# A change to a kernel

A Trainium2 kernel in raw Bass. Each change is traced through the code before it is run; then its result is given, and at the end why.

## The inputs

From the reference program:

~~~python
D_MODEL = 2048
BATCH = 1
SEQ = 256
DEPTH = 2
N_MIXERS = 2
HGRN_EXPAND = 128
HGRN_HEADS = D_MODEL // HGRN_EXPAND
HGRN_F_DIM = HGRN_HEADS * HGRN_EXPAND
HGRN_I_DIM = D_MODEL
HGRN_HEAD_I = HGRN_I_DIM // HGRN_HEADS
CHUNK = 64
CONV_WIDTH = 3
D_FF = 5632
EPS = 1e-6
N_HGRN = (DEPTH + 1) // 2
N_SC = DEPTH // 2
kernel_name = "hgrn2_shortconv_interleaved_trunk"
_drawn_inputs = setup_inputs
def setup_inputs(seed: int = 0) -> dict:
    key = jax.random.key(seed)
    ks = jax.random.split(key, 16)
    f32 = jnp.float32
    def w(k, shape, fan_in):
        return jax.random.normal(k, shape, f32) * (fan_in ** -0.5)
    def gain(k, shape):
        return 1.0 + 0.02 * jax.random.normal(k, shape, f32)
    return {
        "x": jax.random.normal(ks[0], (BATCH, SEQ, D_MODEL), f32),
        "norm_mix": gain(ks[1], (DEPTH, D_MODEL)),
        "norm_ffn": gain(ks[2], (DEPTH, D_MODEL)),
        "hgrn_w_in": w(ks[3], (N_HGRN, D_MODEL, 2 * HGRN_F_DIM + 2 * HGRN_I_DIM), D_MODEL),
        "hgrn_lb_table": 0.1 * jax.random.normal(ks[4], (DEPTH + 1, HGRN_F_DIM), f32),
        "hgrn_out_norm": gain(ks[5], (N_HGRN, HGRN_I_DIM)),
        "hgrn_w_out": w(ks[6], (N_HGRN, HGRN_I_DIM, D_MODEL), HGRN_I_DIM),
        "sc_w_in": w(ks[7], (N_SC, D_MODEL, 3 * D_MODEL), D_MODEL),
        "sc_conv": w(ks[8], (N_SC, CONV_WIDTH, D_MODEL), CONV_WIDTH),
        "sc_w_out": w(ks[9], (N_SC, D_MODEL, D_MODEL), D_MODEL),
        "ffn_w_up": w(ks[10], (DEPTH, D_MODEL, 2 * D_FF), D_MODEL),
        "ffn_conv": w(ks[11], (DEPTH, CONV_WIDTH, 2 * D_FF), CONV_WIDTH),
        "ffn_w_down": w(ks[12], (DEPTH, D_FF, D_MODEL), D_FF),
        "final_norm": gain(ks[13], (D_MODEL,)),
    }
def setup_inputs(seed=0):
    import zlib
    import numpy as np
    out = dict(_drawn_inputs(seed))
    spreads = {}
    factors = {'hgrn_lb_table': 7.612, 'hgrn_out_norm': 3.49, 'final_norm': 7.726, 'norm_ffn': 5.137}
    for name, (base, spread) in spreads.items():
        noise = np.random.default_rng([zlib.crc32(name.encode()), seed]).standard_normal(out[name].shape)
        drawn = base * np.exp(spread * noise) if base else spread * noise
        out[name] = __import__('jax').numpy.asarray(drawn.astype(out[name].dtype))
    for name, factor in factors.items():
        out[name] = (out[name] * factor).astype(out[name].dtype)
    return out
~~~

## The kernel

This version passes the check below. Parts that the changes do not touch are left out, as marked.

~~~python
from contextlib import ExitStack
import concourse.bass as bass
from concourse import mybir
F32 = mybir.dt.float32
F32R = mybir.dt.float32r
U8 = mybir.dt.uint8
ALU = mybir.AluOpType
ACT = mybir.ActivationFunctionType
P = 128
D = 2048
T = 256
FF = 5632
TAPS = 3
EPS = 1e-6
DT = D // P
FT = FF // P
HEADS = 16
TG = 4
GC = TG * P
KC = 2
KW = 4
TW = 2
GW = TW * P
RING = 4
STAGES = 2
SETS = 2
# ... lines 27 to 35 left out
class Phase:
    def __init__(self, before, n, groups, k_tiles, scales=0, corrects=True, parts=2, wide_group=None):
        self.n, self.groups, self.cpg, self.parts = n, groups, k_tiles // KC, parts
        self.cpi, self.api = groups * self.cpg, groups * parts
        self.wide_group = wide_group
        wide_parts = 0 if wide_group is None else parts
        self.scales, self.corrections = scales, self.api - wide_parts if corrects else 0
        self.c0 = before.c0 + before.n * before.cpi if before else 0
        self.a0 = before.a0 + before.n * before.api if before else 0
        self.scaled0 = before.scaled0 + before.n * before.scales if before else 0
        self.corr0 = before.corr0 + before.n * before.corrections if before else 0
        assert self.cpi % RING == 0 and self.c0 % RING == 0 and self.api % SETS == 0
    def wide(self, g):
        return self.parts == 1 or g == self.wide_group
    def steps(self, first, g):
        if self.wide(g):
            order = [(0, k) for k in range(self.cpg)]
# ... lines 53 to 59 stand in the diff
            order = [(part, k) for part in range(2) for k in range(self.cpg // 2)]
        last = self.cpg // (1 if self.wide(g) else self.parts) - 1
        return [(part, k, k == 0, k == last) for part, k in order]
    def runs(self, first, g, end):
        single = self.parts == 1 or self is HGRN_IN and first and g == 0
        paired = 0 if single else self.cpg - RUN if self is HGRN_OUT and first and g == 0 else end
        return [range(k, k + RUN) for k in range(0, paired, RUN)] + [range(k, k + 1) for k in range(paired, end)]
V_GROUP = 2
# ... lines 68 to 84 stand in the diff
S_RS_HGRN = 0
WARM = 16
S_HGRN = S_RS_HGRN + 1
LEVEL, OUTPUT = range(2)
PLAN = [(3, LEVEL, 0), (5, LEVEL, 1), (6, LEVEL, 2), (8, LEVEL, 3), (10, LEVEL, 4),
        (12, LEVEL, 5), (13, LEVEL, 6), (14, LEVEL, -1), (15, LEVEL, 7), (17, OUTPUT, 0)]
# ... lines 91 to 97 stand in the diff
S_RS_OUT = S_HGRN + HGRN_STAGES * HGRN_IN.n
S_RS_UP0 = S_RS_OUT + 1
S_DOWN = S_RS_UP0 + 1
# ... lines 101 to 108 stand in the diff
    if end > 2:
        with e.Fori(1, end) as i:
            body(i, False)
    elif end == 2:
        body(1, False)
    if peel_last:
        body(phase.n - 1, False)
def trunk(nc, x, parameters, hgrn_w_in, hgrn_w_out, sc_w_in, sc_w_out, ffn_w_up, ffn_w_down, final_norm, identity,
          level_masks, out):
    with ExitStack() as ctx:
        def sb(name, shape, dt=F32):
            return ctx.enter_context(nc.sbuf_tensor(name, shape, dt))
        def sem(name):
            return ctx.enter_context(nc.semaphore(name))
        with nc.sbuf_tensor("act", [P, FT, 2, T], F32R) as act:
            pass
        act_low = sb("act_low", [P, DT, 2, T], F32R)
        scratch_at = ExitStack()
        def scratch(name, shape, dt=F32):
            return scratch_at.enter_context(nc.sbuf_tensor(name, shape, dt))
        fpre = scratch("fpre", [P, TG, T])
        suf = scratch("suf", [P, TG, T])
        qh = scratch("qh", [P, TG, T])
        kh = scratch("kh", [P, TG, T])
        ql = scratch("ql", [P, 2, TG, P])
        kl = scratch("kl", [P, 2, TG, P])
        vt = scratch("vt", [P, TG, 2, P])
        a_diag = scratch("a_diag", [P, TG, 2, P])
        a_off = scratch("a_off", [P, TG, P])
        x_mirror = scratch("x_mirror", [P, DT, 2, P], F32R)
# ... lines 139 to 144 stand in the diff
        h_tok = scratch("h_tok", [P, T // P, D])
        final_w = scratch("final_w", [P, D])
        scratch_at.close()
        xn = sb("xn", [P, DT, 2, T], F32R)
        raw = sb("raw", [P, RING, KW, GW])
        w_parts = sb("w_parts", [P, RING, KW, 2, GW], F32R)
        corr = sb("corr", [P, TW, T])
        pad = sb("pad", [P, TG, T + TAPS - 1])
        ta = sb("ta", [P, TG, T])
        tb = sb("tb", [P, TG, T])
        sq_acc = sb("sq_acc", [P, 2, T])
        std = sb("std", [P, T + 2])
        rs = sb("rs", [P, T + 2])
        sq_tok = sb("sq_tok", [P, DT // TG, T // P])
# ... lines 159 to 167 left out
        acc = ctx.enter_context(nc.psum_tensor("acc", [P, SETS, TW, 2 * T], F32))
        side = ctx.enter_context(nc.psum_tensor("side", [P, STAGES, TG * T], F32))
        w_loaded = [sem(f"w_loaded{n}") for n in range(RING)]
# ... lines 171 to 174 left out
        x_loaded = [sem(f"x_loaded{n}") for n in range(DT // TG)]
# ... lines 176 to 180 left out
        hi_used = sem("hi_used")
        lo_used = sem("lo_used")
        acc_free = sem("acc_free")
        corr_ready = sem("corr_ready")
        scaled_ready = sem("scaled_ready")
# ... lines 186 to 202 left out
        mirror_ready = sem("mirror_ready")
        act_ready = sem("act_ready")
        var_ready = sem("var_ready")
        std_ready = sem("std_ready")
        gate_sig = sem("gate_sig")
        conv_ready = sem("conv_ready")
        silu_ready = sem("silu_ready")
        qk_ready = sem("qk_ready")
        product_ready = sem("product_ready")
        product_hi_ready = sem("product_hi_ready")
# ... lines 213 to 218 stand in the diff
        sq_tok_ready = sem("sq_tok_ready")
        first_block_done = sem("first_block_done")
        y_ready = sem("y_ready")
        y_scale = sem("y_scale")
        y_tok_ready = sem("y_tok_ready")
        y_last_ready = sem("y_last_ready")
        y_scaled = sem("y_scaled")
        y_stored = sem("y_stored")
# ... lines 227 to 237 stand in the diff
        def at(i, per, first):
            return i * per + first
        def rows_of(wide, w, k, part, col):
            if wide:
                return w[k * KC * P:(k + 1) * KC * P, bass.ds(col, GC)].rearrange("(k p) n -> p k n", p=P)
            return w[k * KW * P:(k + 1) * KW * P, bass.ds(col + part * GW, GW)].rearrange("(k p) n -> p k n", p=P)
        def raw_slot(wide, c):
            if wide:
                return raw[:, c % RING].rearrange("p a n -> p (a n)").rearrange("p (k n) -> p k n", k=KC)
            return raw[:, c % RING]
        @block.sync
        def _(sp):
            def move_h(m, a, q):
                src = turned_to[m % 2][a * QUARTER:(a + 1) * QUARTER].rearrange("p (b q n) -> p b q n", q=4, n=P)
# ... lines 252 to 262 stand in the diff
                                load_late_parameters()
                            sp.wait_ge(lo_ready, at(i, phase.cpi, c + 1))
                            sp.sem_inc(loads_begun, 1)
                            if first and phase is DOWN1:
                                for m, begin in enumerate(MOVE_H_AT):
                                    step = g * phase.cpg + kk - begin
                                    if step == 0:
                                        sp.wait_ge(h_turned, m + 1)
                                    if 0 <= step < 8:
                                        for q in range(step % 2 * 2, step % 2 * 2 + 2):
                                            move_h(m, step // 2, q)
                            if first and c == 0:
                                load_first(rows_of(phase.wide(g), w, k, part, column(i, g)))
                                continue
                            sp.dma_start(raw_slot(phase.wide(g), c), rows_of(phase.wide(g), w, k, part, column(i, g))) \
                                .then_inc(w_loaded[c % RING], 16)
                loop(sp, phase, body)
            def load_x(g):
                sp.dma_start(h[:, g * TG:(g + 1) * TG, :], x[:, g * TG:(g + 1) * TG, :]).then_inc(x_loaded[g], 16)
            def load_late_parameters():
                sp.dma_start(par[:, SC_CONV:], parameters[:, SC_CONV:]).then_inc(conv_par_loaded, 16)
                sp.dma_start(masks[:], level_masks).then_inc(masks_loaded, 16)
                sp.dma_start(ident[:], identity).then_inc(ident_loaded, 16)
            def load_first(rows):
                sp.dma_start(raw[:, 0, 0:KW // 2], rows[:, 0:KW // 2]).then_inc(first_rows_loaded, 16)
                sp.dma_start(raw[:, 0, KW // 2:], rows[:, KW // 2:]).then_inc(w_loaded[0], 16)
# ... lines 289 to 300 stand in the diff
                sp.dma_start(y[:, b, 2 * GC:3 * GC], y_tok[:, b, 2 * GC:3 * GC]).then_inc(y_stored, 16)
                sp.wait_ge(y_last_ready, b + 1)
                sp.dma_start(y[:, b, 3 * GC:], y_tok[:, b, 3 * GC:]).then_inc(y_stored, 16)
            sp.wait_ge(y_stored, 16 * 4 * (T // P))
        @block.gpsimd
        def _(pool):
            for t in (ones, sq_acc, pad):
                nc.gpsimd.memset(t[:], 1.0 if t is ones else 0.0).then_inc(inits, 1)
            nc.gpsimd.memset(sum_ones[:].bitcast(F32), 1.0).then_inc(inits, 1)
            nc.gpsimd.memset(a_diag[:], 0.0).then_inc(inits, 1)
        @block.scalar
        def _(act_e):
            act_e.dma_start(par[:, 0:SC_CONV], parameters[:, 0:SC_CONV]).then_inc(par_loaded, 16)
            act_e.dma_start(h[:, TW:TG, :], x[:, TW:TG, :]).then_inc(x_loaded[0], 16)
            def split(i, phase, c):
                act_e.wait_ge(w_loaded[c % RING], at(i, 4 * phase.cpi, 16 * (c // RING + 1)))
                act_e.wait_ge(hi_used, at(i, phase.cpi, c + 1))
                nc.scalar.activation(w_parts[:, c % RING, :, 0, :], raw[:, c % RING], ACT.Copy).then_inc(hi_ready, 1)
            def correction(i, phase, g, part, c):
                act_e.wait_ge(lo_used, at(i, phase.cpi, c + 1 + RING))
                a = g * phase.parts + part
                act_e.wait_ge(acc_free, at(i, phase.api, phase.a0 + a + SETS))
                nc.scalar.activation(corr[:], acc[:, a % SETS, :, T:], ACT.Copy).then_inc(corr_ready, 1)
            def values(i, b, c):
                if b == 0:
                    act_e.wait_ge(first_values_done, at(i, 1, 1))
                else:
                    act_e.wait_ge(lo_used, at(i, HGRN_IN.cpi, c + 1 + RING))
                nc.scalar.activation(vt[:, :, b, :], acc[:, b, 0, :].rearrange("p (j d) -> p j d", j=TG), ACT.Copy,
                                     scale=rs[:, T + b:T + b + 1]).then_inc(acc_free, 1)
            def phase_of(phase, pieces, peel_last=False, ahead=None):
                def body(i, first):
                    for g in range(phase.groups):
                        for kk, (part, _, _, ends) in enumerate(phase.steps(first, g)):
                            if ahead:
                                ahead(i, g, kk)
                            c = phase.c0 + g * phase.cpg + kk
                            last = isinstance(i, int) and i * phase.cpi + c + RING >= CHUNKS
                            if ends and g == phase.wide_group:
                                values(i, 0, c)
                            if not last:
                                split(i, phase, c + RING)
                            if ends and g == phase.wide_group:
                                values(i, 1, c)
                            elif ends and phase.corrections:
                                correction(i, phase, g, part, c)
                            pieces(i, first, g, kk)
                loop(act_e, phase, body, peel_last)
            def input_high_parts(g):
                act_e.wait_ge(x_loaded[g], 16)
                for part in range(TG // TW):
                    high_parts(g * TG + part * TW, NORM_MIX, TW).then_inc(input_hi_ready, 1)
            def root(n, width=T):
                act_e.wait_ge(var_ready, n + 1)
# ... lines 355 to 360 left out
            def residual(i, r, part, tile, weight):
                act_e.wait_ge(h_ready, at(i, 4, r + part + 1))
# ... lines 363 to 365 left out
            def residual_phase(phase, r0, weight, rs_n=None, carry=None):
                def pieces(i, first, g, kk):
                    if carry and first:
                        carry(g, kk)
                    if rs_n is not None and first and (g, kk) == (0, RS_AT):
                        root(rs_n)
                    part, _, _, ends = phase.steps(first, g)[kk]
                    tile = i * (2 * TG) + g * TG
                    if rs_n is not None and kk == phase.cpg - 1:
                        for part in range(phase.parts):
                            residual(i, r0 + g * phase.parts, part, tile, weight)
                    elif rs_n is None and ends:
                        residual(i, r0 + g * phase.parts, part, tile, weight)
                phase_of(phase, pieces)
            def up_phase(phase, n, rs_n):
# ... lines 381 to 389 stand in the diff
            act_e.wait_ge(par_loaded, 16)
            act_e.wait_ge(first_x_loaded, 16)
            high_parts(0, NORM_MIX, TW).then_inc(input_hi_ready, 1)
            act_e.wait_ge(first_rows_loaded, 16)
            act_e.wait_ge(hi_used, 1)
            nc.scalar.activation(w_parts[:, 0, 0:KW // 2, 0, :], raw[:, 0, 0:KW // 2], ACT.Copy).then_inc(first_rows_ready, 1)
            act_e.wait_ge(x_loaded[0], 16)
            high_parts(TW, NORM_MIX, TW).then_inc(input_hi_ready, 1)
            act_e.wait_ge(w_loaded[0], 16)
            nc.scalar.activation(w_parts[:, 0, KW // 2:, 0, :], raw[:, 0, KW // 2:], ACT.Copy).then_inc(hi_ready, 1)
            for c in range(1, RING):
# ... lines 401 to 403 left out
                if c == BOUND_AT:
                    act_e.wait_ge(lb_max_ready, 1)
                    nc.scalar.activation(lb_exp[:], lb_exp[:], ACT.Exp).then_inc(lb_exp_ready, 1)
            def output_steps(i, g, kk):
                if (g, kk) == (0, 0):
                    act_e.wait_ge(scaled_ready, at(i, HGRN_IN.scales, 3))
                    nc.scalar.activation(tb[:], ta[:], ACT.Sigmoid).then_inc(gate_sig, 1)
                if (g, kk) == (0, 3):
                    s = S_HGRN + HGRN_STAGES - 1
                    act_e.wait_ge(act_ready, at(i, 1, 1))
                    nc.scalar.activation(qh[:], side[:, s % STAGES].rearrange("p (j t) -> p j t", j=TG), ACT.Square) \
                        .then_inc(sq_ready, 1)
            def hgrn(i, first, g, kk):
                if first and g == 0 and kk in X_LATE:
                    input_high_parts(X_LATE[kk])
                if first and g == 0 and kk in SQUARES_AT:
                    n = SQUARES_AT.index(kk)
                    if n >= 2:
                        act_e.wait_ge(sq_sum, n - 1)
# ... lines 423 to 426 left out
                if first and g == 1 and kk % 2 == 1:
                    tiles = slice(kk // 2 * TG, (kk // 2 + 1) * TG)
                    act_e.wait_ge(xn_ready, (kk // 2 + 1) * 2)
# ... lines 430 to 433 left out
            def gates_and_products(i, g, kk):
                if (g, kk) in ((1, 0), (2, 0)):
                    act_e.wait_ge(scaled_ready, at(i, HGRN_IN.scales, g))
                    nc.scalar.activation(tb[:], ta[:], ACT.Sigmoid).then_inc(gate_sig, 1)
                n = (g - V_GROUP) * HGRN_IN.cpg + kk
                if n == PAIR_SPLIT:
                    act_e.wait_ge(product_ready, at(i, 2, 1))
                    nc.scalar.activation(pair_parts[:, 0], kl[:, 0].rearrange("p j t -> p (j t)"), ACT.Copy) \
                        .then_inc(product_hi_ready, 1)
                if n == OWN_HIGH:
                    act_e.wait_ge(product_ready, at(i, 2, 2))
# ... lines 445 to 452 left out
            def down(i, first, g, kk):
# ... lines 454 to 458 left out
                act_e.wait_ge(lo_used, DOWN0.c0 + (n + 1) * DOWN0.cpg + RING)
                if n:
                    act_e.wait_ge(stage_done, S_DOWN + n)
                for b in range(T // P):
                    o = nc.scalar.activation(sums[:, b], acc[:, (DOWN0.a0 + n) % SETS, b, :], ACT.Copy)
                o.then_inc(acc_free, 1)
# ... lines 465 to 473 left out
            def final(i, first, g, kk):
                if first and (g, kk) == (0, 0):
                    act_e.wait_ge(lo_used, DOWN1.c0 + RING)
                    act_e.dma_start(final_w[:], final_norm.partition_broadcast(P)).then_inc(final_w_loaded, 16)
# ... lines 478 to 484 left out
            def squares(n, b):
                act_e.wait_ge(sum_ready, n * (T // P) + b + 1)
# ... lines 487 to 489 left out
            def finish(b):
                act_e.wait_ge(var_ready, 6 + b)
                nc.scalar.activation(std[:, b:b + 1], std[:, b:b + 1], ACT.Sqrt).then_inc(std_ready, 1)
                act_e.wait_ge(y_ready, 2 * (T // P))
                act_e.wait_ge(y_scale, b + 1)
                for n in range(2):
                    y = y_tok[:, b, n * GC:(n + 1) * GC]
                    nc.scalar.activation(y, y, ACT.Copy, scale=rs[:, b:b + 1]).then_inc(y_scaled, 1)
                for n in range(2):
                    act_e.wait_ge(y_scaled, 2 * b + n + 1)
                    act_e.dma_start(out[0].rearrange("(b p) n -> p b n", p=P)[:, b, n * GC:(n + 1) * GC],
                                    y_tok[:, b, n * GC:(n + 1) * GC]).then_inc(y_stored, 16)
            phase_of(DOWN1, final, peel_last=True)
        @block.vector
        def _(dve):
# ... lines 505 to 515 left out
            def phase_of(phase, pieces, peel_last=False, ahead=None, into=None):
                def body(i, first):
                    links[2] = 0
                    for g in range(phase.groups):
                        for kk, (part, _, _, ends) in enumerate(phase.steps(first, g)):
                            c = phase.c0 + g * phase.cpg + kk
                            last = isinstance(i, int) and i * phase.cpi + c + RING >= CHUNKS
                            if ahead:
                                ahead(i, first, g, kk)
                            early = first and phase is HGRN_IN and g == 0
                            if early and ends:
                                corrected(i, phase, g, part, into(g))
                            if not last:
                                split(i, phase, c + RING)
                            if ends and phase.corrections and not early and g != phase.wide_group:
                                corrected(i, phase, g, part, into(g))
                            pieces(i, first, g, kk)
                    if first:
                        links[1] = links[2]
                    assert links[1] == links[2]
                links[1] = 0
                loop(dve, phase, body, peel_last)
                links[0] += phase.n * links[1]
                links[1] = links[2] = 0
            def split(i, phase, c):
                dve.wait_ge(hi_ready, at(i, phase.cpi, c + 1))
                dve.wait_ge(lo_used, at(i, phase.cpi, c + 1))
                v.tensor_tensor(w_parts[:, c % RING, :, 1, :], raw[:, c % RING],
                                w_parts[:, c % RING, :, 0, :].bitcast(F32), ALU.subtract).then_inc(lo_ready, 1)
# ... lines 545 to 549 left out
            def rms(n, stage, width=T):
# ... lines 551 to 555 left out
                v.sem_inc(stage_free, 1)
                dve.wait_ge(std_ready, n + 1)
                then(v.reciprocal(rs[:, 0:width], std[:, 0:width]))
            def corrected(i, phase, g, part, dst):
# ... lines 560 to 562 left out
                v.tensor_tensor(dst[:, part * TW:(part + 1) * TW, :], acc[:, a % SETS, :, 0:T], corr[:], ALU.add) \
                    .then_inc(acc_free, 1)
            def await_corrected(i, phase, g):
                dve.wait_ge(acc_free, at(i, phase.api, phase.a0 + (g + 1) * phase.parts + SETS))
            def scaled(i, phase, g, n, dst):
                await_corrected(i, phase, g)
                v.tensor_tensor(dst, dst, rs[:, None, 0:T].to_broadcast([P, TG, T]), ALU.mult) \
                    .then_inc(scaled_ready, 1)
            def await_scaled(i, phase, n):
                dve.wait_ge(scaled_ready, at(i, phase.scales, phase.scaled0 + n + 1))
# ... lines 573 to 586 left out
            def split_act(i, tile, src):
                dst = act[:, bass.ds(tile, TG), :, :]
                link(v.tensor_copy(dst[:, :, 0, :], src), i)
                v.tensor_tensor(dst[:, :, 1, :], src, dst[:, :, 0, :].bitcast(F32), ALU.subtract).then_inc(act_ready, 1)
            late = [0, 0]
            carried = []
# ... lines 593 to 609 left out
            def residual_phase(phase, r0, sq0, weight, rs_n=None, rs_stage=None, ahead=None):
                carry = carried.pop() if carried else None
                def pieces(i, first, g, kk):
# ... lines 613 to 621 left out
                    if rs_n is not None and kk == phase.cpg - 1:
                        await_corrected(i, phase, g)
                        link(v.tensor_tensor(tb[:], tb[:], rs[:, None, 0:T].to_broadcast([P, TG, T]), ALU.mult), i)
                        for part in range(phase.parts):
                            dst = h[:, bass.ds(tile + part * TW, TW), :]
                            v.tensor_tensor(dst, dst, tb[:, part * TW:(part + 1) * TW, :], ALU.add).then_inc(h_ready, 1)
                        for part in range(phase.parts):
                            dve.wait_ge(h_ready, at(i, 4, r + part + 1))
                            normed(i, phase, r, sq, part, tile, weight)
                    elif rs_n is None and ends:
                        a = g * phase.parts + part
                        c = phase.c0 + g * phase.cpg + kk
                        dst = h[:, bass.ds(tile + part * TW, TW), :]
                        dve.wait_ge(lo_used, at(i, phase.cpi, c + 1 + RING))
                        link(v.tensor_tensor(dst, dst, acc[:, a % SETS, :, 0:T], ALU.add), i)
                        v.tensor_tensor(dst, dst, acc[:, a % SETS, :, T:], ALU.add).then_inc(h_ready, 1)
                        dve.wait_ge(h_ready, at(i, 4, r + part + 1))
# ... lines 639 to 687 stand in the diff
                then(v.tensor_tensor(lb_max[:], lb_max[:], table[:, 2], ALU.max))
                v.tensor_tensor(lb_exp[:], table, lb_max[:, None, :].to_broadcast([P, 3, HEADS]), ALU.subtract) \
                    .then_inc(lb_max_ready, 1)
            def lower_bound_rest():
                dve.wait_ge(lb_exp_ready, 1)
                then(v.tensor_tensor(lb_max[:], lb_exp[:, 0], lb_exp[:, 1], ALU.add))
                then(v.tensor_tensor(lb_max[:], lb_max[:], lb_exp[:, 2], ALU.add))
                then(v.reciprocal(lb_max[:], lb_max[:]))
                then(v.tensor_tensor(lb[:], lb_exp[:, 0], lb_max[:], ALU.mult))
                then(v.tensor_scalar(one_less_lb[:], lb[:], -1.0, 1.0, ALU.mult, ALU.add))
            v.sem_inc(lo_ready, RING)
            v.sem_inc(acc_free, SETS)
            v.sem_inc(stage_free, STAGES)
# ... lines 701 to 718 left out
            def level_operands(i, m):
# ... lines 720 to 724 left out
                if n == 1:
                    link(v.tensor_tensor(q_to, halves(qh[:], n)[:, :, 1], pre[:, :, 1], ALU.mult), i)
                    v.tensor_tensor(kl[:, buf].rearrange("p j (w n) -> p (j w) n", n=n), q_to, halves(kh[:], n)[:, :, 0],
                                    ALU.mult).then_inc(product_ready, 1)
# ... lines 729 to 732 left out
                if n == P:
                    v.tensor_tensor(kl[:, buf], kh[:, :, 0:P], suf[:, :, 0:P], ALU.mult).then_inc(qk_ready, 1)
# ... lines 735 to 772 left out
            def late_link(i, ins):
                late[1] += 1
                ins.then_inc(late_chain, 1)
                dve.wait_ge(late_chain, at(i, late_links, late[1]))
            def output_steps(i, g, kk):
                if g:
                    return
                if kk == 0:
                    late[1] = 0
                    dve.wait_ge(stage_done, at(i, HGRN_STAGES, S_HGRN + HGRN_STAGES - 1))
                    v.sem_inc(stage_seen, 1)
# ... lines 784 to 787 left out
                if kk == 2:
# ... lines 789 to 797 left out
                    dst = act[:, bass.ds(i * TG, TG), :, :]
                    v.tensor_tensor(dst[:, :, 1, :], tb[:], dst[:, :, 0, :].bitcast(F32), ALU.subtract) \
                        .then_inc(act_ready, 1)
            def output_sums(i, g, kk):
# ... lines 802 to 804 left out
                v.sem_inc(stage_free, 1)
# ... lines 806 to 812 left out
            def hgrn(i, first, g, kk):
# ... lines 814 to 816 left out
                if first and g == 0 and kk in SQUARES_AT:
# ... lines 818 to 822 left out
                    if n_sq == DT // TG - 1:
                        v.sem_inc(sq_sum, 1)
# ... lines 825 to 827 left out
                    else:
                        v.sem_inc(sq_sum, 1)
# ... lines 830 to 846 left out
                if n == OWN_PRODUCT:
                    v.tensor_tensor(tb[:], qh[:], kh[:], ALU.mult).then_inc(product_ready, 1)
            def levels(i, first, g, kk):
# ... lines 850 to 853 left out
                if n == 0:
                    dve.wait_ge(gate_sig, at(i, 3, 2))
                    v.scalar_tensor_tensor(out=qh[:], in0=ta[:], scalar=float(P) ** -0.5, in1=tb[:],
                                           op0=ALU.mult, op1=ALU.mult).then_inc(qk_ready, 1)
# ... lines 858 to 864 left out
                for stage in done:
                    dve.wait_ge(stage_done, at(i, HGRN_STAGES, S_HGRN + stage + 1))
                    v.sem_inc(stage_seen, 1)
# ... lines 868 to 888 left out
            def turned_residual(n):
                s, r = S_DOWN + n, 8 + n * (TG // TW)
                dve.wait_ge(stage_done, s + 1)
                for part in range(TG // TW):
                    dst = h[:, n * TG + part * TW:n * TG + (part + 1) * TW, :]
# ... lines 894 to 896 left out
                v.sem_inc(stage_free, 1)
# ... lines 898 to 934 left out
            def final(i, first, g, kk):
# ... lines 936 to 939 left out
                if first and g * DOWN1.cpg + kk in TURN_H_AT:
                    m = TURN_H_AT.index(g * DOWN1.cpg + kk)
                    if m == 1:
                        dve.wait_ge(act_ready, 2 * (DT // TG) + UP0.n + UP1.n)
                    if m >= 2:
                        dve.wait_ge(h_moved[m % 2], 16 * 16)
                    v.transpose(turned_to[m % 2],
                                h[:, m * TG:(m + 1) * TG, :].rearrange("p j (b n) -> p b j n", n=QUARTER)).then_inc(h_turned, 1)
# ... lines 948 to 958 left out
                dve.wait_ge(hi_used, DOWN1.c0 + (n + 1) * DOWN1.cpg + RING)
                if n == 2:
                    for moved in h_moved:
                        dve.wait_ge(moved, 16 * 16 * 2)
# ... lines 963 to 966 left out
                for b in range(T // P):
                    dve.wait_ge(sum_ready, n * (T // P) + b + 1)
                    if b == T // P - 1:
                        v.sem_inc(acc_free, 1)
# ... lines 971 to 977 left out
            def finish(n, g, b, cols):
                if b == 0:
                    dve.wait_ge(first_block_done, 1)
                else:
                    dve.wait_ge(hi_used, CHUNKS + RING)
                v.tensor_tensor(features(y_tok[:, b, cols]), by_feature(h_tok[:, b, cols]),
                                features(acc[:, g % SETS, b, :]), ALU.add).then_inc(sum_ready, 1)
                dve.wait_ge(sq_tok_ready, n * (T // P) + b + 1)
                v.scalar_tensor_tensor(out=std[:, b:b + 1], in0=sq_tok[:, n, b:b + 1], scalar=1.0 / D,
                                       in1=sq_part[:, b:b + 1], op0=ALU.mult, op1=ALU.add).then_inc(var_ready, 1)
                dve.wait_ge(std_ready, 6 + b)
                v.reciprocal(rs[:, b:b + 1], std[:, b:b + 1]).then_inc(y_scale, 1)
# ... lines 990 to 992 left out
                v.tensor_scalar(y, y, rs[:, b:b + 1], None, ALU.mult).then_inc(y_tok_ready, 1)
                v.scalar_tensor_tensor(out=y_tok[:, b, cols], in0=y_tok[:, b, cols], scalar=rs[:, b:b + 1],
                                       in1=final_w[:, cols], op0=ALU.mult, op1=ALU.mult).then_inc(y_last_ready, 1)
            phase_of(DOWN1, final, True)
        @block.tensor
        def _(pe):
# ... lines 999 to 1017 left out
            def feature_highs(to, c, src, k, begin, second_half=None):
# ... lines 1019 to 1026 left out
                o.then_inc(hi_used, 1)
            def feature_lows(to, c, src, k, end):
# ... lines 1029 to 1033 left out
                o.then_inc(lo_used, 1)
# ... lines 1035 to 1049 left out
            def value_run(i, first, src, chunks, between):
                for b in range(T // P):
                    for c, k, begin, end in chunks:
                        if begin:
                            pe.wait_ge(acc_free, at(i, HGRN_IN.api, V_GROUP * HGRN_IN.parts + b + 1))
                        if b == 0:
                            pe.wait_ge(hi_ready, at(i, HGRN_IN.cpi, c + 1))
# ... lines 1057 to 1059 left out
                        if b:
                            high.then_inc(hi_used, 1)
                            value_lows(c, b, src, k, end).then_inc(lo_used, 1)
                            between(c)
                    if b == 0:
                        for c, k, begin, end in chunks:
                            pe.wait_ge(lo_ready, at(i, HGRN_IN.cpi, c + 1 + RING))
# ... lines 1067 to 1081 left out
            def last_chunks(to, c0, src, steps):
                for b in range(T // P):
                    for n, (_, k, begin, end) in enumerate(steps):
                        if b == 0:
                            pe.wait_ge(hi_ready, c0 + n + 1)
                            pe.wait_ge(lo_ready, c0 + n + 1 + RING)
                        low, high = wide_tokens(to, c0 + n, src, k, begin, end, [b])
                        if b:
                            low.then_inc(lo_used, 1)
                            high.then_inc(hi_used, 1)
# ... lines 1092 to 1096 left out
            def phase_of(phase, src, ready, ready0, per=1, rs=None, pieces=None, carry=None, rs_at=(0, RS_AT)):
# ... lines 1098 to 1104 left out
                def body(i, first):
                    for g in range(phase.groups):
# ... lines 1107 to 1109 left out
                        for run in phase.runs(first, g, phase.cpg - RING * ends_here):
                            if g == phase.wide_group:
                                c0 = phase.c0 + g * phase.cpg
# ... lines 1113 to 1116 left out
                            for kk in run:
# ... lines 1118 to 1120 left out
                                if begin:
                                    pe.wait_ge(acc_free, at(i, phase.api, phase.a0 + a + 1))
# ... lines 1123 to 1131 left out
                                if not halves:
                                    pe.wait_ge(hi_ready, at(i, phase.cpi, c + 1))
                                to = acc[:, a % SETS]
                                if phase.parts == 1:
                                    pe.wait_ge(lo_ready, at(i, phase.cpi, c + 1 + RING))
                                    low, high = wide_tokens(to, c, src, k, begin, end)
                                    low.then_inc(lo_used, 1)
                                    high.then_inc(hi_used, 1)
# ... lines 1140 to 1147 left out
                            for c, to, k, end in chunks:
                                pe.wait_ge(lo_ready, at(i, phase.cpi, c + 1 + RING))
# ... lines 1150 to 1154 left out
            pe.sem_inc(hi_used, RING)
            pe.sem_inc(lo_used, RING)
# ... lines 1157 to 1159 left out
            def output(i, g, kk):
                if (g, kk) != (0, 1):
                    return
                pe.wait_ge(acc_free, at(i, HGRN_IN.api, (V_GROUP + 1) * HGRN_IN.parts + SETS))
# ... lines 1164 to 1173 left out
            def hgrn(i, first, g, kk):
# ... lines 1175 to 1177 left out
                for s, (after, what, m) in enumerate(PLAN):
                    if n != after or what == OUTPUT:
                        continue
                    if what == LEVEL:
                        if m < 1:
                            parts, halves = (own_parts, 2) if m < 0 else (pair_parts, 1)
# ... lines 1184 to 1216 left out
def kernel(**inputs):
# ... lines 1218 to 1231 left out
    args = [nc.dram_tensor(k, a.shape, mybir.dt.from_np(a.dtype), kind="ExternalInput").ap() for k, a in arrays.items()]
    args.append(nc.dram_tensor("out", (1, T, D), F32, kind="ExternalOutput").ap())
    trunk(nc, *args)
    return run_bass_kernel_spmd(nc, [arrays], core_ids=[0]).results[0]["out"]
~~~

## The check

Each version is built for the chip and then run in the instruction-level simulator with its race detector on. The run must end, and the outputs must be finite and agree with the reference within bounds. A version can fail by a data race, a semaphore race, a deadlock, NaN or inf, wrong values, a read of memory that it has not written, or a refusal by the build. The simulator fills memory that was never written with NaN and refuses most reads of bytes that still belong to an earlier tile. The race detector takes semaphore waits and drains, with what follows from them, as order. Queue order serves between TensorE's matmuls and transposes, except in the row-tile case below; on another engine it does not order a compute instruction's write after an earlier compute instruction's read, whatever the distance. It also counts as data races, when nothing orders them, two engines on one PSUM bank and 32-partition quadrant, reads included; two matmuls from different row tiles of one tiling mode into one bank and quadrant; and two Pool instructions in which different Q7 cores both read or both write the same 16 partitions, the cores being counted from each operand's start partition. A wait on an engine's compute instruction covers its earlier compute instructions. Most reads of SBUF or PSUM bytes last written under another tensor's name are refused, padding included.

## Change 1, to the kernel above

~~~diff
--- before.py
+++ after.py
@@ -53,7 +53,7 @@
         elif first and g == 0 and self is HGRN_OUT:
             order = [(0, 0), (0, 1), (1, 0), (1, 1), (0, 2), (1, 2), (0, 3), (1, 3)]
         elif first and g == 0 and self is HGRN_IN:
-            order = [(part, k) for k in range(self.cpg // 2) for part in range(2)]
+            order = [(0, 0), (1, 0), (0, 1), (1, 1), (0, 2), (0, 3), (1, 2), (1, 3)]
         elif first and g == 0 and self.cpg == 8:
             order = [(0, 0), (0, 1), (1, 0), (0, 2), (1, 1), (0, 3), (1, 2), (1, 3)]
         else:
@@ -68,17 +68,17 @@
 PAIR_SPLIT, OWN_PRODUCT, OWN_HIGH, OWN_LOW = 1, 9, 10, 12
 HGRN_IN = Phase(None, 4, 4, DT, scales=3, wide_group=V_GROUP)
 HGRN_OUT = Phase(HGRN_IN, 2, 2, DT)
-UP0 = Phase(HGRN_OUT, 11, 2, DT, scales=2)
+UP0 = Phase(HGRN_OUT, 11, 2, DT, scales=2, corrects=False, parts=1)
 DOWN0 = Phase(UP0, 2, 2, FT, corrects=False, parts=1)
 SC_IN = Phase(DOWN0, 2, 6, DT, scales=6)
 SC_OUT = Phase(SC_IN, 2, 2, DT, corrects=False)
-UP1 = Phase(SC_OUT, 11, 2, DT, scales=2)
+UP1 = Phase(SC_OUT, 11, 2, DT, scales=2, corrects=False, parts=1)
 DOWN1 = Phase(UP1, 2, 2, FT, corrects=False, parts=1)
 CHUNKS = DOWN1.c0 + DOWN1.n * DOWN1.cpi
-X_LOADED_BEFORE = {2: 1, 4: 2, 6: 3}
+X_LOADED_BEFORE = {2: 1, 4: 2, 5: 3}
 LATE_PARAMETERS_BEFORE = 7
 X_BEFORE_SPLIT = {0: 0, 2: 1}
-X_LATE = {0: 2, 2: 3}
+X_LATE = {0: 2, 1: 3}
 BOUND_AT = 1
 SQUARES_AT = [1, 3, 4, 5]
 SQUARES_BY = [4, 8, 16, 24, 32]
@@ -91,7 +91,7 @@
 LEAD = 2
 TAKE_FIRST_AT = 13
 FOLD_AT = 3
-FOLD_OUT_AT = 5
+FOLD_OUT_AT = 4
 HGRN_STAGES = len(PLAN)
 RS_AT = 6
 LATE_RS_AT = 8
@@ -101,8 +101,10 @@
 S_RS_SC = S_DOWN + DT // TG
 S_RS_UP1, S_H = S_RS_SC + 1, S_RS_SC + 2
 QUARTER = P // 4
-TURN_H_AT = [3, 6, 17, 24]
-MOVE_H_AT = [12, 20, 28, 36]
+TURN_H_AT = [7, 11, 19, 26]
+MOVE_H_AT = [16, 22, 28, 36]
+MOVES = 16
+SCALED_AT, CONV_AT, SILU_AT, PRODUCT_AT, SPLIT_HIGH_AT, SPLIT_LOW_AT = 3, (4, 5), 6, 6, 8, 9
 def loop(e, phase, body, peel_last=False):
     body(0, True)
     end = phase.n - peel_last
@@ -139,6 +141,10 @@
         sq_mirror = scratch("sq_mirror", [P, P])
         sum_ones = scratch("sum_ones", [P, P], F32R)
         pair_parts = scratch("pair_parts", [P, 2, TG * P], F32R)
+        scratch_at.close()
+        scratch("under_turned", [P, (FT - DT - TG) * 2 * T])
+        turned = scratch("turned", [P, T // P, 4, P])
+        moved = scratch("moved", [P, T // P, 4, P])
         scratch_at.close()
         act_high = sb("act_high", [P, FT - DT, 2, T], F32R)
         h = sb("h", [P, DT, T])
@@ -213,6 +219,8 @@
         product_parts_ready = sem("product_parts_ready")
         first_values_done = sem("first_values_done")
         final_w_loaded = sem("final_w_loaded")
+        turned_ready = sem("turned_ready")
+        moved_in = sem("moved_in")
         h_turned = sem("h_turned")
         h_moved = [sem(f"h_moved{n}") for n in range(2)]
         sum_ready = sem("sum_ready")
@@ -227,11 +235,15 @@
         sums = tb[:].rearrange("p j t -> p (j t)").rearrange("p (b n) -> p b n", b=T // P)
         own_parts = act[:, DT - TG:DT].rearrange("p j n t -> p (j n t)").rearrange("p (n c) -> p n c", n=2)
         turned_to = [t.rearrange("p j t -> p (j t)")[:, 0:TG * T] for t in (pad[:], tb[:])]
+        def move(e, a, q):
+            e.dma_start(moved[q * QUARTER:(q + 1) * QUARTER, :, a, :], turned[a * QUARTER:(a + 1) * QUARTER, :, q, :]) \
+                .then_inc(moved_in, 16)
         def by_feature(t):
             return t.rearrange("p (a j f) -> p j a f", a=4, f=QUARTER)
         def features(t):
             return t.rearrange("p (j a f) -> p j a f", a=4, f=QUARTER)
         y_tok = h[:].rearrange("p j t -> p (j t)").rearrange("p (b n) -> p b n", b=T // P)
+        moved_groups = {UP0: 0, UP1: UP0.n * UP0.groups}
         block = ctx.enter_context(nc.Block())
         def mirrored(tokens):
             return tokens[..., ::-1]
@@ -252,11 +264,20 @@
                 first = m * GC + a * P
                 sp.dma_start(h_tok[q * QUARTER:(q + 1) * QUARTER, :, first:first + P], src[:, :, q, :]) \
                     .then_inc(h_moved[m % 2], 16)
-            def stream(phase, w, column):
+            def move_half(i, phase, g):
+                sp.wait_ge(turned_ready, at(i, phase.groups, moved_groups[phase] + g + 1))
+                for a in (2, 3):
+                    for q in range(4):
+                        move(sp, a, q)
+            def stream(phase, w, column, up=None):
                 def body(i, first):
                     for g in range(phase.groups):
                         for kk, (part, k, _, _) in enumerate(phase.steps(first, g)):
                             c = phase.c0 + g * phase.cpg + kk
+                            if up is phase and kk == phase.cpg - 1 and (g or not first):
+                                move_half(i if g else i - 1, phase, 1 - g)
+                            if up and up is not phase and first and (g, kk) == (0, up.cpg - 1):
+                                move_half(up.n - 1, up, up.groups - 1)
                             if first and phase is HGRN_IN and g == 0 and kk in X_LOADED_BEFORE:
                                 load_x(X_LOADED_BEFORE[kk])
                             if first and phase is HGRN_IN and (g, kk) == (0, LATE_PARAMETERS_BEFORE):
@@ -289,12 +310,12 @@
             sp.dma_start(h[:, 0:TW, :], x[:, 0:TW, :]).then_inc(first_x_loaded, 16)
             stream(HGRN_IN, hgrn_w_in[0], lambda i, g: i * GC + [D, 0, 2 * D, 3 * D][g])
             stream(HGRN_OUT, hgrn_w_out[0], lambda i, g: i * (2 * GC) + g * GC)
-            stream(UP0, ffn_w_up[0], lambda i, g: i * GC + g * FF)
-            stream(DOWN0, ffn_w_down[0], lambda i, g: i * (2 * GC) + g * GC)
+            stream(UP0, ffn_w_up[0], lambda i, g: i * GC + g * FF, UP0)
+            stream(DOWN0, ffn_w_down[0], lambda i, g: i * (2 * GC) + g * GC, UP0)
             stream(SC_IN, sc_w_in[0], lambda i, g: i * (2 * GC) + (g // 3) * GC + [D, 2 * D, 0][g % 3])
             stream(SC_OUT, sc_w_out[0], lambda i, g: i * (2 * GC) + g * GC)
-            stream(UP1, ffn_w_up[1], lambda i, g: i * GC + g * FF)
-            stream(DOWN1, ffn_w_down[1], lambda i, g: i * (2 * GC) + g * GC)
+            stream(UP1, ffn_w_up[1], lambda i, g: i * GC + g * FF, UP1)
+            stream(DOWN1, ffn_w_down[1], lambda i, g: i * (2 * GC) + g * GC, UP1)
             y = out[0].rearrange("(b p) n -> p b n", p=P)
             for b in range(T // P):
                 sp.wait_ge(y_tok_ready, b + 1)
@@ -381,9 +402,14 @@
                 def pieces(i, first, g, kk):
                     if first and (g, kk) == (0, RS_AT):
                         root(rs_n)
-                    if (g, kk) == (1, 2):
+                    if (g, kk) == (1, SILU_AT):
                         act_e.wait_ge(conv_ready, at(i, 1, n + 1))
                         nc.scalar.activation(ta[:], ta[:], ACT.Silu).then_inc(silu_ready, 1)
+                    if kk == phase.cpg - 1:
+                        act_e.wait_ge(turned_ready, at(i, phase.groups, moved_groups[phase] + g + 1))
+                        for a in (0, 1):
+                            for q in range(4):
+                                move(act_e, a, q)
                 phase_of(phase, pieces)
             act_e.wait_ge(inits, 1)
             nc.scalar.activation(std[:, 0:1], ones[:, 0:1], ACT.Copy)
@@ -639,49 +665,70 @@
                         v.sem_inc(acc_free, 1)
                         normed(i, phase, r, sq, part, tile, weight)
                 phase_of(phase, pieces, ahead=ahead, into=lambda g: tb)
+            def turn_group(i, phase, g):
+                a = phase.a0 + g
+                dve.wait_ge(hi_used, at(i, phase.cpi, phase.c0 + (g + 1) * phase.cpg + RING))
+                dve.wait_ge(lo_used, at(i, phase.cpi, phase.c0 + (g + 1) * phase.cpg + RING))
+                for b in range(T // P):
+                    o = v.transpose(turned[:, b], acc[:, a % SETS, b, :].rearrange("p (j q f) -> p q j f", q=4, f=QUARTER))
+                o.then_inc(turned_ready, 1)
+                dve.wait_ge(turned_ready, at(i, phase.groups, moved_groups[phase] + g + 1))
+                v.sem_inc(acc_free, 1)
+            def scaled_moved(i, phase, g, dst):
+                group = moved_groups[phase] + g + 1
+                dve.wait_ge(moved_in, at(i, phase.groups * MOVES * 16, group * MOVES * 16))
+                by_block = [P, T // QUARTER, TG, QUARTER]
+                v.tensor_tensor(dst.rearrange("p j (s t) -> p s j t", t=QUARTER),
+                                moved[:].rearrange("p b a (j t) -> p (b a) j t", j=TG),
+                                rs[:, 0:T].rearrange("p (s t) -> p s t", t=QUARTER)[:, :, None, :].to_broadcast(by_block),
+                                ALU.mult).then_inc(scaled_ready, 1)
             def up_phase(phase, n, rs_n, rs_stage, conv):
                 late_links = 7
                 late_base = late[0]
-                def late_steps(i, g, kk):
+                u = pad[:, :, TAPS - 1:]
+                def late_steps(i, step):
                     def late_link(ins):
                         late[1] += 1
                         ins.then_inc(late_chain, 1)
                         dve.wait_ge(late_chain, at(i, late_links, late_base + late[1]))
-                    if g or kk > 4:
-                        return
-                    if kk == 0:
+                    dst = act[:, bass.ds(i * TG, TG), :, :]
+                    if step == SCALED_AT:
                         late[1] = 0
+                        scaled_moved(i, phase, 1, u)
+                    elif step == CONV_AT[0]:
                         await_scaled(i, phase, 1)
                         convolve(late_link, tb, conv + FT + i * TG, 2 * FT, (0, 1))
-                    elif kk == 1:
+                    elif step == CONV_AT[1]:
                         late_link(convolve(late_link, tb, conv + FT + i * TG, 2 * FT, (2, 3)))
-                    elif kk == 2:
+                    elif step == PRODUCT_AT:
                         dve.wait_ge(silu_ready, at(i, 1, n + 1))
                         late_link(v.tensor_tensor(tb[:], ta[:], tb[:], ALU.mult))
-                    elif kk == 3:
-                        late_link(v.tensor_copy(act[:, bass.ds(i * TG, TG), 0, :], tb[:]))
-                    else:
-                        dst = act[:, bass.ds(i * TG, TG), :, :]
+                    elif step == SPLIT_HIGH_AT:
+                        late_link(v.tensor_copy(dst[:, :, 0, :], tb[:]))
+                    elif step == SPLIT_LOW_AT:
                         v.tensor_tensor(dst[:, :, 1, :], tb[:], dst[:, :, 0, :].bitcast(F32), ALU.subtract) \
                             .then_inc(act_ready, 1)
                         assert late[1] == late_links
+                def turns(i, first, g, kk):
+                    if kk == phase.cpg - 1:
+                        turn_group(i, phase, g)
                 def pieces(i, first, g, kk):
                     if first and (g, kk) == (0, FOLD_AT):
                         fold_squares(rs_n)
                     if first and (g, kk) == (0, RS_AT):
                         rms(rs_n, rs_stage)
                     if not first:
-                        late_steps(i - 1, g, kk)
-                    if kk == phase.cpg - 1:
-                        scaled(i, phase, g, g, pad[:, :, TAPS - 1:])
-                    if (g, kk) == (1, 0):
+                        late_steps(i - 1, g * phase.cpg + kk)
+                    if (g, kk) == (1, SCALED_AT):
+                        scaled_moved(i, phase, 0, u)
+                    if (g, kk) == (1, CONV_AT[0]):
                         await_scaled(i, phase, 0)
                         convolve(lambda ins: link(ins, i), ta, conv + i * TG, 2 * FT, (0, 1))
-                    if (g, kk) == (1, 1):
+                    if (g, kk) == (1, CONV_AT[1]):
                         convolve(lambda ins: link(ins, i), ta, conv + i * TG, 2 * FT, (2, 3)).then_inc(conv_ready, 1)
-                phase_of(phase, pieces, into=lambda g: pad[:, :, TAPS - 1:])
+                phase_of(phase, pieces, ahead=turns)
                 late[0] += late_links * phase.n
-                carried.append(lambda g, kk: late_steps(phase.n - 1, g, kk))
+                carried.append(lambda g, kk: late_steps(phase.n - 1, kk) if g == 0 else None)
             def lower_bound():
                 table = par[:, LB:LB + 3 * HEADS].rearrange("p (r h) -> p r h", r=3)
                 then(v.tensor_tensor(lb_max[:], table[:, 0], table[:, 1], ALU.max))
~~~

### Trace

1. Hunks in order.
   - `steps`: a new first-group order for `HGRN_IN`.
   - UP0/UP1: `corrects=False, parts=1`. `X_LOADED_BEFORE` and `X_LATE` move x group 3 one step earlier.
   - `FOLD_OUT_AT` 5→4, new `TURN_H_AT`/`MOVE_H_AT`, and new UP step constants.
   - SBUF scratch `under_turned`, `turned`, `moved`; semaphores `turned_ready`, `moved_in`; helper `move`.
   - sync: `move_half`, `stream(..., up)`.
   - scalar: Silu moves to step 6 and eight moves are added.
   - vector: `turn_group`, `scaled_moved`, respaced `late_steps`.

2. HGRN_IN order. Chunk 5 is now (0,3), so x group 3 is needed one step sooner. sync issues `load_x(3)` before chunk 5, after `lo_ready` 5 (chunk 0 split). ScalarE step 1 runs `split` of chunk 5, needing `hi_used` 6 (PE chunk 1, x group 0 only), then `input_high_parts(3)`. No cycle there. Part 0 now ends at step 5. ScalarE's correction waits `lo_used` 10; chunk 5's low split came at VectorE step 1. ScalarE's split of chunk 9 needs load 9, hence `lo_ready` 10, also from VectorE step 1. Progress holds.

3. Does `corrected` at step 5, now before square sum n=3, clobber a square buffer? The buffers and `into(0)` are in omitted lines, so this cannot be settled here. The use of `FOLD_OUT_AT` is also omitted.

4. Phase counts. UP api is 2*1 = 2, cpi 16, both legal for the asserts. UP0.a0 = 32+8 = 40, DOWN0.a0 = 40+22 = 62, both even, so `a % SETS` agrees between PE (relative) and `turn_group` (absolute). `acc_free` gains one per group in `turn_group`; PE waits a0+a+1 with two initial credits, so group a waits for group a−2. The corrections count is 0 on both engines, so no `corr_ready` is awaited unpaired. Wide loads take 256 rows by 512 columns, the same 1024 words per slot. `column` is `i*GC + g*FF`, right for a wide group. PE's wait on xn for wide chunks is omitted.

5. Space and aliasing. `act_high` is 28*2048 = 57344 bytes. `under_turned` is 24*512*4 = 49152, and `turned` and `moved` are 4096 each: total 57344, exactly the region. They lie over act tiles 40..43, and over HGRN scratch (x_mirror's tail, sq_mirror, sum_ones, pair_parts on the printed sizes). The first `turned` write is at UP0 (0,7), after `hi_used` covers PE's earlier reads and after `rms` at (0,6). Tile group i=9 ends at byte 49152, so only i=10 overlaps. It is written at late steps 8 and 9, in DOWN0/DOWN1.

6. Are those tiles written while `turned` or `moved` is still read? Late step 3 waits for all `moved_in`, so the DMA reads of `turned` are over; `await_scaled` at step 4 orders VectorE's own read of `moved`. The act write at step 8 is ordered after both, and PE reads bytes last written as `act`. In UP1 the first turn waits for `hi_used`, past DOWN0.

7. Data layout. 32×32 blocks transpose in place within each partition group: `turned[32a+f, b, q, 32j+t]` = acc token 128b+32a+t, feature 128j+32q+f. `move` puts quadrant a, column q at partitions 32q+f: `moved[32q+f, b, a, 32j+t]`. `p (b a) j t` gives s = 4b+a, token 32s+t, partition the feature within tile j. `rs` is indexed 32s+t and broadcast over j. The result matches `dst`'s `p s j t`. Each operand has at most three free dims, as `by_feature` has in `finish`. One PSUM operand feeds the transpose, a 4-byte read, which VectorE may make.

8. Reuse of `turned`/`moved`. Turn g=0 is at (0,7); `scaled_moved` g=0 at (1,3) waits for 16 DMAs × 16 = 256. Turn g=1 at (1,7) follows that. The next moves wait for the next `turned_ready`, which covers VectorE's read of `moved`. So only one group's DMAs are in flight on `moved_in` and only its full total is awaited: the DMA page's warning about a shared semaphore is met. Values: UP0 first 256, last 44/2 → 22*256 = 5632; UP1 continues to 11264.

9. Deadlock over sync. The moves for g=0 sit before load (1,7). sync passed load (1,6) with the split of (1,2), done at VectorE (0,6). The turn at (0,7) needs PE through (0,7), whose low split was at (0,3). VectorE (1,3) splits (1,7), whose load follows the moves, then waits for moves already issued. For g=1 the same happens one iteration later with `move_half(i-1, phase, 1)`. The last is in DOWN at (0,7): `at(10, 2, 2)` = 22, right; UP1 gives 44. ScalarE's own wait at kk=7 follows its split of the chunk four ahead, so PE is not starved.

10. PSUM. `turn_group` reads both banks of a set after `hi_used` and `lo_used`, waits for its own `turned_ready`, then frees. PE writes the other set. No bank is shared.

11. Reuse of pad, ta and tb on VectorE. The last ta-convolution op is unlinked, but `turn_group` at (1,7) waits for `turned_ready` from a later VectorE instruction, which covers it before pad is rewritten at step 3. The last tb read (step 9) is covered the same way by (1,7). Silu at ScalarE (1,6) waits `conv_ready` from VectorE (1,5); the product at late step 6 waits `silu_ready` and is linked before ta is rewritten at (1,4). The same convolve, product and copy calls remain, so seven late links is unchanged.

12. DOWN1. The pad turn at 7 comes after the late convolution, linked at step 5. The tb turn at 11 waits `act_ready`, raised at step 9. Moves occupy sync steps 16–23, 22–29, 28–35, 36–43, inside 44. Turn m=2 at 19 waits for moves through sync step 23, which needs chunk 19 split (VectorE 15). Turn m=3 at 26 needs step 29, chunk 25 split (VectorE 21). Neither blocks.

13. `final_w` overlays xn and the wait written in `final` is on `lo_used`; could UP1's last high matmul still read xn? With h_tok at 0..16383, final_w covers bytes 16384–24575, tiles 8–11; the last wide chunk reads tiles 14 and 15. Disjoint, and earlier chunks are finished.

14. Weighing. No printed line yields a fault. The riskiest new access is the `moved`/`turned` overlay on act tiles 40..43, closed by `dve.wait_ge(moved_in, ...)` with `await_scaled`. What remains is unseen: the buffer of the squares beside the earlier correction, the earlier fold, and PE's xn wait. Forecast: it should pass, a data race or wrong values in the omitted early steps being the main alternative.

Verdict before the run: it passes the check (chance of passing: 75 in 100).

### Result

The version passed the check. It also gave the right result on a Trainium2 chip.

## Why change 1 passed

A near version deadlocked:

~~~text
DeadlockException: Deadlock detected!
simulate(): machine quiescent with 12 timeline(s) still parked — deadlock:
  The program has branches, so an instruction said to be still to come may never run.
  Core 0: DVE is stuck at I-7306 (TensorTensor, kernel.py:1022): h_moved1 (Sem157) is 384 and must be >= 512. Everything found on this core that adds to it has run; SP I-1883 (DMACopy, kernel.py:265) is the last in program order.
[cut]
~~~

From that version to this one:

~~~diff
--- before.py
+++ after.py
@@ -102,6 +102,6 @@
 S_RS_UP1, S_H = S_RS_SC + 1, S_RS_SC + 2
 QUARTER = P // 4
-TURN_H_AT = [7, 11, 18, 28]
-MOVE_H_AT = [16, 24, 32, 40]
+TURN_H_AT = [7, 11, 19, 26]
+MOVE_H_AT = [16, 22, 28, 36]
 MOVES = 16
 SCALED_AT, CONV_AT, SILU_AT, PRODUCT_AT, SPLIT_HIGH_AT, SPLIT_LOW_AT = 3, (4, 5), 6, 6, 8, 9
~~~

The place that could most easily break is the schedule of the turned blocks of `h` in `DOWN1`. sync issues them only under `if 0 <= step < 8:`, two per step, inside the loop over chunks. `DOWN1` has 2 groups of 22 chunks, so the steps run 0 to 43, and a move that begins at b needs b + 7 <= 43. `MOVE_H_AT = [16, 22, 28, 36]` ends exactly at 43, as the kernel before the change did with its own last entry of 36.

The near version's last entry was 40. Only steps 40 to 43 existed, so m = 3 issued 8 of its 16 DMAs. Semaphore `h_moved1` then had 256 from m = 1 plus 8 * 16 = 128, which is 384. VectorE waits `dve.wait_ge(moved, 16 * 16 * 2)`, which is 512. The message gives both numbers, and says that everything found that adds to the semaphore has run.

The turns also fit. m = 2 at 19 waits for the moves through sync step 23, whose load needs chunk 19 split at VectorE step 15. m = 3 at 26 waits for those through step 29, whose load needs chunk 25 split at step 21. The rule comes from the code and the message: each step index of a move must exist in the loop.

The trace in hindsight. Step 12 decided it: it listed "16–23, 22–29, 28–35, 36–43, inside 44", the bound that the near version broke, and it recounted the waits behind the turns at 19 and 26 rightly. The final step named a different access as the riskiest, though the near run points at the move schedule.

Step 3 and part of step 4 rested on left-out lines. The pass settles their doubts for this version in the simulator, and the right result on a chip agrees for the run made there.

To carry over. When start steps of work spread over a loop are changed, add each start to its length less one and compare it with the loop's last index, then compare the increments actually issued with the final wait.
